# A change to a kernel

A Trainium2 kernel in raw Bass. Each change is traced through the code before it is run; then its result is given, and at the end why.

## The inputs

From the reference program:

~~~python
D_MODEL = 2048
BATCH = 1
SEQ = 256
DEPTH = 1
N_META = 16
BLOCK = 128
PAD = BLOCK - N_META
MIX_W = D_MODEL
GROUP_W = MIX_W // 4
SSM_W = GROUP_W
SSM_H = 16
SSM_G = SSM_W // SSM_H
SSM_P = 64
ML_HEADS = 4
ML_DH = GROUP_W // ML_HEADS
ML_CONV = 4
FX_HEADS = 4
FX_DH = GROUP_W // FX_HEADS
POOL_WINDOWS = (2, 4, 8, 16)
POOL_GW = GROUP_W // len(POOL_WINDOWS)
D_FF = 4 * D_MODEL
EPS = 1e-6
NEG = -1e30
IN_SPLIT = (SSM_W, GROUP_W, GROUP_W, GROUP_W, GROUP_W, ML_HEADS, ML_HEADS, GROUP_W, GROUP_W, GROUP_W, FX_HEADS, GROUP_W)
IN_COLS = sum(IN_SPLIT)
F32 = jnp.float32
_first_inputs = first_inputs
_narrow_inputs = first_inputs
DEPTH_2 = 2
MLA_HEADS = 8
MLA_NOPE_DIM = 128
MLA_ROPE_DIM = 64
MLA_V_DIM = 128
Q_LORA_RANK = 512
KV_LORA_RANK = 256
MLA_WIDTH = MLA_HEADS * MLA_V_DIM
RET_HEADS = 8
RET_QK_DIM = 128
RET_V_DIM = 128
RET_WIDTH = RET_HEADS * RET_V_DIM
RET_CHUNK = 128
MIX_WIDTH = MLA_WIDTH + RET_WIDTH
D_FF_2 = 4 * D_MODEL
Q_BLOCK = 128
def setup_inputs(seed=0):
    out = dict(first_inputs(seed))
    for name, value in second_inputs(seed + 1).items():
        if name != "x":
            out[name + "_2"] = value
    return out
def setup_inputs(seed=0):
    import zlib
    import numpy as np
    out = dict(_drawn_inputs(seed))
    spreads = {}
    factors = {'attn_norm_2': 8.0,
     'q_norm_2': 8.0,
     'kv_norm_2': 8.0,
     'w_uq_2': 4.157,
     'beta_attn_2': 64.0,
     'beta_ret_2': 8.0,
     'mlp_norm_2': 8.0,
     'final_norm_2': 7.726}
    for name, (base, spread) in spreads.items():
        noise = np.random.default_rng([zlib.crc32(name.encode()), seed]).standard_normal(out[name].shape)
        drawn = base * np.exp(spread * noise) if base else spread * noise
        out[name] = __import__('jax').numpy.asarray(drawn.astype(out[name].dtype))
    for name, factor in factors.items():
        out[name] = (out[name] * factor).astype(out[name].dtype)
    return out
~~~

## The kernel

This version passes the check below. Parts that the changes do not touch are left out, as marked.

~~~python
import math
from contextlib import ExitStack
import numpy as np
import concourse.bass as bass
from concourse import mybir
F32 = mybir.dt.float32
F32R = mybir.dt.float32r
I32 = mybir.dt.int32
ALU = mybir.AluOpType
ACT = mybir.ActivationFunctionType
AX = mybir.AxisListType
P = 128
# ... lines 13 to 36 left out
DEPTH2 = 2
W_IN2 = 4928
C_Q, C_KV, C_KR, C_RQ, C_RK, C_RV, C_RG = 0, 512, 768, 832, 1856, 2880, 3904
HEADS2 = 8
DN, DR = 128, 64
MLA_SCALE = (DN + DR) ** -0.5
RET_SCALE = 128 ** -0.5
ROPE_BASE = 10000.0
LOG_GAMMA = [math.log1p(-2.0 ** (-5 - h)) for h in range(HEADS2)]
V_PRE_MIX, V_PRE_FFN, V_LAM_RE, V_LAM_IM, V_LOG_DT, V_D, V_GLU_B, V_CONV, V_ML_G, V_POOL = (
    0, 16, 32, 48, 64, 80, 84, 92, 124, 128)
V_LAYER, V_PER_LAYER = 132, 54
V_ATTN, V_QN, V_KVN, V_BETA, V_MLP = 0, 16, 20, 22, 38
V_ALL = V_LAYER + DEPTH2 * V_PER_LAYER
N_ROW_LOADS, N_ROW_LOADS2 = 7, 1 + 6 * DEPTH2
N_SSM_LOADS = 6
M_SQUARED, M_SUMMED, M_ROOT, M_SCALED, M_TURNED, M_GAINED, M_HIGH, M_LOW = range(1, 9)
NEG = -1e30
def constants():
    t, s = np.arange(P)[:, None], np.arange(P)[None, :]
    tri = np.where(s <= t, 0.0, NEG)
    zero = np.zeros((P, P))
    select = np.zeros((P, HEADS1, P))
    for h in range(HEADS1):
        select[h, h, :] = 1.0
    q = np.arange(SEQ)[None, :]
    inv64 = np.float32(ROPE_BASE) ** (-np.arange(0, DR, 2, dtype=np.float32) / np.float32(DR))
    inv128 = np.float32(ROPE_BASE) ** (-np.arange(0, P, 2, dtype=np.float32) / np.float32(P))
    parts = dict(
        ident=np.eye(P),
        eps=np.full((P, 1), EPS),
        mask_mla=np.concatenate([tri, zero, tri], 1),
        mask_fox=np.concatenate([zero[:, :META], tri, zero[:, :META], zero, tri], 1),
        mask_ml=np.concatenate([-tri.T, zero, -tri.T], 1),
        rel=np.where(q >= t, q - t, 1e9),
        select=select.reshape(P, HEADS1 * P),
        inv=np.broadcast_to(np.concatenate([inv64, inv128])[None, :], (P, 96)),
    )
    at, place = 0, {}
    for name, a in parts.items():
        place[name] = (at, a.shape[1])
        at += a.shape[1]
    return np.concatenate(list(parts.values()), 1).astype(np.float32), place
NORM = dict(ss=1, rsr=1, tr=8, trhi=8, xt=8)
STAGES = dict(
    first_norm=dict(ss=1, rsr=1, xn=2, tr=KD, trhi=KD, xt=KD), w_in1=dict(quad=10, tile=18, evA=36),
    w_out=dict(quad=5, done=3), post=dict(sq=RT * CHUNKS, ssum=RT, ss=RT, resid=CHUNKS),
    pre_ffn=NORM, up=dict(quad=16, tile=48, uph=64, upd=64),
    pre_attn=NORM, attn=dict(quad=16, done=33, evA=18, evD=18),
    lora_norm=dict(ss=1, rsr=1, tr=3, trhi=3, xt=3), rope=dict(rope=2),
    heads=dict(tT=9, evT=8, sc=16, wr=8, dS=16, nb=8, pr=8, xp=8, pt=8, vv=16, oo=8, gn=8, evR=1, oq=8, mls=5),
    mixed=dict(grc=1, gsq=1, slu=1, ret=1, msum=1, mx=1, mla=1, tr=8, trhi=8, xt=8),
    add_o=dict(resid=CHUNKS), down=dict(quad=16, sth=128, stl=128, done=RT * CHUNKS - 2), add_ffn=dict(resid=CHUNKS))
U_STAGE, GATE_STAGE = 0, 1
PROJECTED = {0: (COL_U, T_U), 2: (COL_FQ, T_FQ), 3: (COL_FQ + 512, T_FK), 4: (COL_FQ + 1024, T_FV),
             5: (COL_MQ, T_MQ), 6: (COL_MQ + 512, T_MK), 7: (COL_PU, T_PU), 8: (COL_MQ + 1024, T_MV),
             9: (COL_MQ + 1536, T_MO)}
LAST = 9
def tiles_before(q):
    return 0 if q == 0 else 4 * (q - 1)
MIX_PANELS = [("mix", 0), ("glu", 0), ("glu", 1), ("mix", 1), ("glu", 2), ("glu", 3)] + [("mix", i) for i in (2, 3, 4, 5, 8, 6, 7, *range(9, 16))]
MIX_ORDER = (4, 5, 6, 7, 0, 1, 2, 3)
def mix_bank(r, n):
    return 4 * (n // 2) + 2 * r + n % 2
LAYER = ("pre_attn", "attn", "lora_norm", "rope", "heads", "mixed", "add_o", "pre_ffn", "up", "down", "add_ffn")
def column_groups():
    out, panel, done, ev = {}, 0, 0, 0
    for name, n, ks, widths in (("lat", 8, 2, (512, C_RQ - 512)), ("rq", 8, 2, (512, 512)), ("uq0", 2, 2, (4 * DR, 4 * DN)),
                                ("uq1", 2, 2, (4 * DR, 4 * DN)), ("kv0", 2, 1, (512, 512)), ("kv1", 2, 1, (512, 512)),
                                ("rk", 8, 2, (512, 512)), ("rv", 8, 2, (512, 512)), ("rg", 8, 2, (512, 512)),
                                ("o0", 8, 2, (512, 512)), ("o1", 8, 2, (512, 512))):
        out[name] = dict(first=panel, n=n, ks=ks, widths=widths, done=done, ev=ev)
        panel += n
        done += RT * len(widths) - 1
        ev += len(widths)
    return out
GROUP = column_groups()
PANEL_OF = [(name, i) for name, g in GROUP.items() for i in range(g["n"])]
HEAD_PANEL, OUT_PANEL, LAYER_PANELS = GROUP["rk"]["first"], GROUP["o0"]["first"], len(PANEL_OF)
def panel_width(p):
# ... lines 117 to 129 stand in the diff
SQUARED = ((0, 2), (2, 4), (4, 6), (6, 7), (7, 8))
class Steps:
    def __init__(self):
        self.n = {k: 0 for stage in STAGES.values() for k in stage}
        self.per_layer = {k: sum(STAGES[s].get(k, 0) for s in LAYER) for k in self.n}
    def stage(self, name):
        at = {}
        for k, steps in STAGES[name].items():
            n = self.n[k]
            at[k] = n
            self.n[k] = n + steps
        if "done" in at:
            at["chunks"], at["end"] = STAGES[name]["done"] + 1, 4 * self.n["quad"]
        return at
    def peek(self, name):
        n = dict(self.n)
        at = self.stage(name)
        self.n = n
        return at
    def enter(self):
        self.entry = dict(self.n)
    def leave(self):
        for k, n in self.n.items():
            assert n - self.entry[k] == self.per_layer[k], k
def build(nc, A, out, place, n_const):
    with ExitStack() as ctx:
        def sb(name, shape, dtype=F32):
            return ctx.enter_context(nc.sbuf_tensor(name, shape, dtype))
        raw = sb("raw", [P, 4, 2048])
        whi = sb("whi", [P, 2, 2048], F32R)
        wlo = sb("wlo", [P, 2, 2048], F32R)
        xT_at = -(-nc.sbuf_base // 32) * 32
        xT1 = sb("xT", [P, KD, 2, L], F32R)
        xT = xT1[:, :, :, :].rearrange("p k s t -> p (k s t)")[:, 0:KD * 2 * SEQ].rearrange(
            "p (k n) -> p k n", k=KD)
        stage_at = -(-nc.sbuf_base // 32) * 32
        stage = sb("stage", [P, 4, 2 * SEQ], F32R)
        under_xT = nc.alloc_sbuf_tensor_at("under_xT", [P, 4096], F32, offset=xT_at + 4 * KD // 2 * 2 * SEQ)
        under_stage = nc.alloc_sbuf_tensor_at("under_stage", [P, 4 * 2 * SEQ], F32, offset=stage_at)
        x = sb("x", [P, RT, D])
        big = sb("big", [P, 16384])
        small_at = -(-nc.sbuf_base // 32) * 32
        small = sb("small", [P, 2048])
        ckv = nc.alloc_sbuf_tensor_at("ckv", [P, 2, 2 * SEQ], F32R, offset=small_at)
        cst = sb("cst", [P, n_const])
        cols = sb("cols", [P, V_ALL])
        def layer_cols(layer):
            return cols[:, V_LAYER + layer * V_PER_LAYER:V_LAYER + (layer + 1) * V_PER_LAYER]
        ss = sb("ss", [P, 24])
        ss_parts = ss[:, 16:24]
        rs = sb("rs", [P, 16])
        R_ATTN, R_Q, R_KV, R_MLA, R_FFN, R_POST = 0, 2, 4, 6, 8, 10
        ps = ctx.enter_context(nc.psum_tensor("ps", [P, 8, 512], F32))
        def const(name, rows=P):
            at, n = place[name]
            return cst[0:rows, at:at + n]
        ident = const("ident")
        eps = const("eps")
        select = const("select").rearrange("p (h n) -> p h n", h=HEADS1)
        def carve(mem, at, *shape):
            n = int(np.prod(shape))
            v = mem[:, at:at + n]
            if len(shape) == 2:
                return v.rearrange("p (a b) -> p a b", a=shape[0])
            if len(shape) == 3:
                return v.rearrange("p (a b c) -> p a b c", a=shape[0], b=shape[1])
            return v
        hT = carve(big, 0, FF // P, SEQ)
        pT = carve(big, 0, 36, L)
        WORK = 36 * L
        bur, bui, st1, st2, st3, st4 = [carve(big, WORK + 2 * L * i, 2, L) for i in range(2, 8)]
        prm = carve(big, WORK + 16 * L, 15, ST)
        yT = carve(big, WORK + 16 * L + 24 * ST, UT, SEQ)
        load_b = carve(big, WORK, 2, ST, SSM_H)
        bbar = carve(big, WORK + 512, 2, ST, SSM_H)
        zb = carve(big, WORK + 1024, 2, ST, 32)
        load_c = carve(big, WORK + 2048, 2, UT, P)
        Bt = carve(small, 0, 2, UT, P)
        Ct = carve(small, 1024, 2, ST, 32)
        fox_p = carve(big, WORK, 416)
# ... lines 210 to 423 left out
        def _(pe):
# ... lines 425 to 910 left out
            for layer in range(DEPTH2):
# ... lines 912 to 1007 left out
                def between(p, pos):
# ... lines 1009 to 1017 left out
                    if q == mla_turn(0):
# ... lines 1019 to 1022 left out
                    for i in range(8):
                        if q == mla_turn(i) + MLA_SCORES:
                            head_scores(i)
                        if q == ret_turn(i) + RET_SCORES:
                            head_scores(8 + i)
                    for i in range(8):
                        if q == mla_turn(i) + MLA_PROBS:
                            prob_transposes(i)
                    for i in range(8):
                        if q == mla_turn(i) + MLA_VALUES:
                            head_values(i)
                        if q == ret_turn(i) + RET_VALUES:
# ... lines 1035 to 1190 left out
        def _(act):
# ... lines 1192 to 1543 left out
            for layer in range(DEPTH2):
# ... lines 1545 to 1641 left out
                def slot(q):
# ... lines 1643 to 1646 left out
                    for i in range(8):
                        if q == mla_turn(i) + MLA_SCORES + 1:
                            softmax(i)
                        if q == ret_turn(i) + RET_VALUES:
                            head_out(i)
                    for g, (h0, h1) in enumerate(SQUARED):
                        if q == mla_turn(h1 - 1) + MLA_VALUES + 2:
                            mla_squares(g)
                    if q == mla_turn(7) + MLA_VALUES + 4:
# ... lines 1656 to 1754 left out
        def _(dve):
# ... lines 1756 to 2285 left out
            for layer in range(DEPTH2):
# ... lines 2287 to 2328 left out
                    dve.wait_ge(sig["done"], at["done"] + GROUP[name]["done"] + 2)
                    copy(dst(1, half), psum(bank + 3, GROUP[name]["widths"][0]).rearrange("p (h n) -> p h n", h=4))\
                        .then_inc(sig["evD"], 1)
                    dve.wait_ge(sig["pan"], P0 + GROUP[name]["first"] + GROUP[name]["n"])
                    copy(dstT(4 * half + 2), psum(bank + 1).rearrange("p (h r n) -> p h r n", h=2, r=RT)).then_inc(sig["evD"], 1)
                def rope_turned():
                    dve.wait_ge(sig["tT"], heads["tT"] + 1)
                    dve.memset(krT[DR:P, 0, :], 0.0)
                    dve.memset(krT[0:DR, 1, :], 0.0)
                    for j in range(2):
                        copy(qrT[:, 2 * j:2 * j + 2, :].rearrange("p j n -> p (j n)"), psum(Y + 3 - j))
                    copy(krT[0:DR, 0, :], psum(Y, SEQ, DR))
                    copy(krT[DR:P, 1, :], psum(Y, SEQ, DR)).then_inc(sig["evR"], 1)
                def scores(i):
                    s_, bank = soft[:, i % 2, :], Y + 1
                    dve.wait_ge(sig["sc"], heads["sc"] + i + 1)
                    if 2 <= i < 10:
                        dve.wait_ge(sig["pr"], heads["pr"] + i - 1)
                    elif i >= 10:
                        dve.wait_ge(sig["vv"], heads["vv"] + i - 1)
                    if i >= 8:
                        h = i - 8
                        dve.wait_ge(sig["wr"], heads["wr"] + h + 1)
                        stt(s_[:, 0:SEQ], psum(bank, SEQ), RET_SCALE, decay[:, h % 2, :], MUL, MUL)
                        stt(s_[:, SEQ:384], psum(bank, P, at=SEQ), RET_SCALE, decay[:, h % 2, 0:P], MUL, MUL).then_inc(sig["dS"], 1)
                    else:
                        stt(s_, psum(bank, 384), -MLA_SCALE, const("mask_mla"), MUL, SUB).then_inc(sig["dS"], 1)
                        dve.drain()
                        for r, (c0, c1) in enumerate(((0, P), (P, 384))):
                            last = dve.tensor_reduce(hl[:, i, r:r + 1], s_[:, c0:c1], AX.X, ALU.min)
                        last.then_inc(sig["nb"], 1)
                def weights(m):
                    dve.wait_ge(sig["xp"], heads["xp"] + m + 1)
                    if m:
                        dve.wait_ge(sig["vv"], heads["vv"] + m)
                    copy(probT, psum(Y + 2, 384)).then_inc(sig["pt"], 1)
                    dve.reciprocal(hl[:, m, 4:4 + RT], hl[:, m, 2:2 + RT])
                def normalised(m):
                    dve.drain()
                    dve.wait_ge(sig["vv"], heads["vv"] + m + 1)
                    for r in range(RT):
                        last = ts(qn[:, r, m, :], psum(Y + 3, P, at=r * P), hl[:, m, 4 + r:5 + r], None, MUL)
                    last.then_inc(sig["oq"], 1)
                def ret_moments(h):
                    dve.wait_ge(sig["vv"], heads["vv"] + 8 + h + 1)
                    for r in range(RT):
                        last = dve.bn_stats(moments[:, 8 * r + h, :], psum(Y + 3, P, at=r * P))
                    last.then_inc(sig["gn"], 1)
                    dve.drain()
                    for r in range(RT):
                        last = dve.bn_aggr(meanvar[:, 8 * r + h, :], moments[:, 8 * r + h, :])
                    if h == 7:
                        last.then_inc(sig["grc"], 1)
                def ret_normalised():
                    dve.wait_ge(sig["gsq"], mixed["gsq"] + 1)
                    dve.reciprocal(gstat[:, 2, :], gstat[:, 2, :])
                    dve.drain()
                    dve.wait_ge(sig["oo"], heads["oo"] + 8)
                    for r in range(RT):
                        for h in range(HEADS2):
                            o = proj[:, r, C_RQ + h * P:C_RQ + (h + 1) * P]
                            ts(o, o, meanvar[:, 8 * r + h, 0:1], gstat[:, 2, 8 * r + h:8 * r + h + 1], SUB, MUL)
                def ret_gated():
                    dve.drain()
                    dve.wait_ge(sig["slu"], mixed["slu"] + 1)
                    for r in range(RT):
                        last = tt(proj[:, r, C_RQ:C_RK], proj[:, r, C_RQ:C_RK], proj[:, r, C_RG:W_IN2], MUL)
                    last.then_inc(sig["ret"], 1)
                def mla_sums():
                    dve.wait_ge(sig["mls"], heads["mls"] + len(SQUARED))
                    dve.tensor_reduce(ss[:, R_MLA:R_MLA + RT], gstat[:, 3, :].rearrange("p (r h) -> p r h", r=RT)[:, :, 0:len(SQUARED)],
                                      AX.X, ADD).then_inc(sig["msum"], 1)
                def mla_scaled():
                    dve.wait_ge(sig["mx"], mixed["mx"] + 1)
                    dve.reciprocal(rs[:, R_MLA:R_MLA + RT], rs[:, R_MLA:R_MLA + RT])
                    dve.drain()
                    for r in range(RT):
                        last = ts(qn[:, r, :, :], qn[:, r, :, :], rs[:, R_MLA + r:R_MLA + r + 1], None, MUL)
                    last.then_inc(sig["mla"], 1)
                def slot(q):
# ... lines 2409 to 2421 stand in the diff
                        if q == ret_turn(i) + RET_VALUES:
                            ret_moments(i)
                    if q == mla_turn(7) + MLA_VALUES + 3:
                        mla_sums()
                    if q == mla_turn(7) + MLA_VALUES + 5:
                        mla_scaled()
                    for b in range(4):
                        if q == mix_turn(b):
                            norm_lo(mixed, lcol[:, V_BETA:V_BETA + KD], (b,), lambda b: Y + 2)
                gains = lcol[:, V_ATTN:V_ATTN + KD]
                begun = 1 if layer else 2
                late = 0 if layer else 1
                if layer == 0:
                    norm_lo(pre, gains, (0,), lambda b: 4 + b)
                    low(0)
                    norm_lo(pre, gains, (1, 2, 3), lambda b: 4 + b)
                    for n in (2, 3):
                        for r in range(RT):
                            added(r, n)
                    dve.wait_ge(sig["lo"], P0 + 2)
                for p in range(LAYER_PANELS):
                    name, i = PANEL_OF[p]
                    end = i == GROUP[name]["n"] - 1
                    for pos in range(3):
                        if HEAD_PANEL <= p < OUT_PANEL:
                            slot(3 * (p - HEAD_PANEL) + pos)
                        if (p, pos) in FFN_TURNS:
                            norm_lo(ffn, lcol[:, V_MLP:V_MLP + KD], (FFN_TURNS[p, pos],), lambda b: Y + b)
                        if pos == 0:
                            if p == RET_MIX_TURN[0] + 1:
                                norm_lo(mixed, lcol[:, V_BETA:V_BETA + KD], (4,), lambda b: X + b - 4)
                            if p + 1 == LAYER_PANELS:
                                first_panel("up")
                            elif p + 1 >= begun:
                                low(p + 1)
                            if p == 1 and layer:
                                norm_lo(pre, gains, LAST_BANKS, lambda b: Y + b - 4)
                            if p in (2, 3) and not layer:
                                norm_lo(pre, gains, (2 * p, 2 * p + 1), lambda b: b)
                            if p == 4 + late:
                                norm_scales(pre, R_ATTN, 1)
                            if p == 9:
                                latent_scales()
                            if p == 11:
                                latents_lo()
                            if p == OUT_PANEL:
                                ret_normalised()
                            if p == OUT_PANEL + 1:
                                ret_gated()
                            if p == RET_MIX_TURN[0] + 1:
                                norm_lo(mixed, lcol[:, V_BETA:V_BETA + KD], (5, 6, 7), lambda b: X + b - 4)
                            if p == GROUP["o1"]["first"]:
                                add_half(at, at["done"] + GROUP["o0"]["done"], 0, Y, P0 + GROUP["o1"]["first"])
                        if pos == 1 and end:
                            if name == "lat":
                                rows_out(name, proj[:, 1, 0:C_RQ], X, rs[:, R_ATTN + 1:R_ATTN + 2])
                            if name == "rq":
                                rows_out(name, proj[:, 1, C_RQ:C_RK], Y, rs[:, R_ATTN + 1:R_ATTN + 2])
                            if name == "uq0":
                                latent_out(name, 0, q_rows, q_turned, X)
                            if name == "uq1":
                                latent_out(name, 1, q_rows, q_turned, Y)
                            if name == "kv0":
                                latent_out(name, 0, v_rows, k_turned, X)
                            if name == "kv1":
                                latent_out(name, 1, v_rows, k_turned, Y)
                            if name == "rk":
                                rows_out(name, proj[:, 1, C_RK:C_RV], X, rs[:, R_ATTN + 1:R_ATTN + 2])
                            if name == "rv":
                                rows_out(name, proj[:, 1, C_RV:C_RG], X, rs[:, R_ATTN + 1:R_ATTN + 2])
                            if name == "rg":
                                rows_out(name, proj[:, 1, C_RG:W_IN2], X, rs[:, R_ATTN + 1:R_ATTN + 2])
                add_half(at, at["done"] + GROUP["o1"]["done"], 1, X, P0 + LAYER_PANELS)
                def last_rows():
                    norm_lo(ffn, lcol[:, V_MLP:V_MLP + KD], LAST_BANKS, lambda b: X + b - 4)
                following = st.peek("pre_attn")
                def next_rows(u):
                    if u == 3:
                        g = layer_cols(layer + 1)[:, V_ATTN:V_ATTN + KD]
                        norm_lo(following, g, (0, 1), lambda b: Y + b)
# ... lines 2502 to 2697 left out
~~~

## The check

Each version is built for the chip and then run in the instruction-level simulator with its race detector on. The run must end, and the outputs must be finite and agree with the reference within bounds. A version can fail by a data race, a semaphore race, a deadlock, NaN or inf, wrong values, a read of memory that it has not written, or a refusal by the build. The simulator fills memory that was never written with NaN and refuses most reads of bytes that still belong to an earlier tile. The race detector takes semaphore waits and drains, with what follows from them, as order. Queue order serves between TensorE's matmuls and transposes, except in the row-tile case below; on another engine it does not order a compute instruction's write after an earlier compute instruction's read, whatever the distance. It also counts as data races, when nothing orders them, two engines on one PSUM bank and 32-partition quadrant, reads included; two matmuls from different row tiles of one tiling mode into one bank and quadrant; and two Pool instructions in which different Q7 cores both read or both write the same 16 partitions, the cores being counted from each operand's start partition. A wait on an engine's compute instruction covers its earlier compute instructions. Most reads of SBUF or PSUM bytes last written under another tensor's name are refused, padding included.

## Change 1, to the kernel above

~~~diff
--- before.py
+++ after.py
@@ -117,13 +117,13 @@
     g = GROUP[PANEL_OF[p][0]]
     return g["ks"] * sum(g["widths"])
 def mla_turn(m):
-    return 2 + 5 * m
+    return 3 + 5 * m
 def ret_turn(h):
-    return 45 + 3 * h
+    return 44 + 3 * h
 def mix_turn(b):
-    return 57 + 3 * b
-MLA_SCORES, MLA_PROBS, MLA_VALUES = 2, 5, 7
-RET_SCORES, RET_VALUES = 2, 4
+    return 59 + 3 * b
+MLA_SCORES, MLA_PROBS, MLA_VALUES = 2, 7, 12
+RET_SCORES, RET_VALUES = 3, 6
 LATENT_TURN, RET_MIX_TURN = (10, 2), (50, 2)
 FFN_TURNS = {(60, 0): 0, (60, 2): 1, (61, 1): 2, (62, 0): 3}
 FIRST_BANKS, LAST_BANKS = range(0, 4), range(4, 8)
@@ -2409,13 +2409,13 @@
                     if q == mla_turn(0):
                         rope_turned()
                     for i in range(8):
-                        if q == mla_turn(i) + MLA_PROBS:
-                            weights(i)
-                    for i in range(8):
                         if q == mla_turn(i) + MLA_SCORES:
                             scores(i)
                         if q == ret_turn(i) + RET_SCORES:
                             scores(8 + i)
+                    for i in range(8):
+                        if q == mla_turn(i) + MLA_PROBS:
+                            weights(i)
                     for i in range(8):
                         if q == mla_turn(i) + MLA_VALUES:
                             normalised(i)
~~~

### Trace

1. Hunks in order.
 - Constants: `mla_turn(m)` goes from 2+5m to 3+5m, `ret_turn(h)` from 45+3h to 44+3h, `mix_turn(b)` from 57+3b to 59+3b. `MLA_PROBS` goes 5→7, `MLA_VALUES` 7→12, `RET_SCORES` 2→3, `RET_VALUES` 4→6. These move calls on PE, ACT and DVE: PSUM banks Y+1, Y+2, Y+3; buffers `soft`, `probT`, `qn`, `hl`; semaphores sc, dS, nb, pr, xp, pt, vv, oq, gn, oo.
 - DVE `slot`: the scores loop now precedes the `weights` loop.

2. Slot range. `HEAD_PANEL` is 8+8+2+2+2+2=24 and `OUT_PANEL` is 48, so q runs 0..71.
 - MLA scores: 5,10,…,40; softmax: 6,…,41; probs: 10,…,45; values: 15,20,…,50.
 - Retention scores: 47,50,…,68; values: 50,53,…,71.
 - Squares for the last group: 52; `mla_sums`: 53; `mla_scaled`: 55; mix: 59,62,65,68.
 All calls land in range, the last at 71, so no call is dropped.

3. Does `scores(i)` overwrite `soft[:, i % 2, :]` while ACT's softmax of head i-2 still reads it? `weights(i-2)` runs at slot 5i and `scores(i)` at 5i+5, so `dve.wait_ge(sig["xp"], heads["xp"] + m + 1)` with m=i-2 has already passed on DVE. For i=2 this is slot 10 against 15. For i=8 it is `weights(6)` at 40 against 47, and for i=9 `weights(7)` at 45 against 50. Closed by the xp wait.

4. Hunk two: at slot 10, `scores(1)` now precedes `weights(0)`. On PE the scores loop also precedes `prob_transposes`, so head_scores(1) comes before prob_transposes(0). `scores(1)` needs sc 2, which PE issues first. The orders agree.

5. Does `weights(m)` hang on `dve.wait_ge(sig["vv"], heads["vv"] + m)`? For m=1, slot 15: PE issues prob_transposes(1), then head_values(0). The latter uses the probT that `weights(0)` wrote at slot 10. vv reaches 1 without help from a later DVE call. For m=7, slot 45: head_values(6) gives vv 7. No cycle here.

6. Y+3 between MLA heads. At slot 15 DVE runs `weights(1)` before `normalised(0)`, so pt 2 no longer implies that Y+3 has been read. head_values(1) at slot 20 would need oq. Its wait is in a part left out; this stays open and is not decided.

7. Slot 50, where the two value streams meet: `mla_turn(7) + MLA_VALUES` = 38+12 = 50, and `ret_turn(0) + RET_VALUES` = 44+6 = 50. Previously these were 44 and 49. The shared loop is `for i in range(8):`, testing MLA head i and then retention head i. At i=0 the retention test is true; the MLA test for head 7 is true only at i=7. So retention head 0 runs before MLA head 7.

8. DVE at slot 50: `ret_moments(0)` first executes `dve.wait_ge(sig["vv"], heads["vv"] + 8 + h + 1)`, which is vv ≥ base+9. `normalised(7)`, which gives oq 8, comes after it in the queue. Base+9 requires both retention head 0's values and head_values(7) to have completed.

9. PE at slot 50: the same loop shape, `if q == mla_turn(i) + MLA_VALUES: head_values(i)` and then `if q == ret_turn(i) + RET_VALUES:`. The retention body is left out, but its place in the loop is printed. Retention head 0's values precede head_values(7). Before them vv stands at base+7, from heads 0..6 (head 6 at slot 45).

10. Can both complete before DVE moves? Both results go to Y+3: `normalised` reads `psum(Y + 3, P, at=r * P)` and `ret_moments` reads the same slices. Retention head 0's values should follow the eviction of MLA head 7, that is oq base+8. That increment is `normalised(7)`, queued behind `ret_moments(0)`, which waits for vv base+9. PE therefore waits for DVE and DVE for PE. If instead the second product waits for the first to be read (gn 1), gn is raised by the `bn_stats` after the same vv wait, and the cycle is the same.

11. Could PE lack any such wait? Then head_values(7) overwrites Y+3 before `ret_moments(0)` reads it, so the moments of head 0 are those of MLA head 7. ACT's `head_out(0)`, also at slot 50, may touch that bank beside PE. That would give a race or wrong values. The exact PE wait is left out, but no guard makes the order work.

12. Remaining places. `mla_sums` at 53 and `mla_scaled` at 55 follow the squares at 52 and precede mix at 59. `scores(9)`, also at slot 50, precedes these calls on DVE and waits only for pr base+8, given after slot 41. `scores(10)` comes at 53, past the block.

13. Forecast: the reversed pair at slot 50 is certain on every schedule. Most likely the run stops, with DVE at vv base+9 and PE at the reuse of Y+3. A race on Y+3 is the weaker alternative, if the unseen PE code relied on dS or pt for that order, in which case step 6 would bite earlier.

Verdict before the run: it deadlocks (chance of passing: 4 in 100).

### Result

The version deadlocked.

~~~text
DeadlockException: Deadlock detected!
simulate(): machine quiescent with 10 timeline(s) still parked — deadlock:
  Core 0: DVE waits for PE, PE waits for DVE.
  The program has branches, so an instruction said to be still to come may never run.
  Core 0: DVE is stuck at I-16493 (BNStats, kernel.py:2375): vv (Sem200) is 7 and must be >= 9. PE I-6452 (Matmult, kernel.py:993) would add 1, but comes 3 instructions after I-6449, where PE is stuck; 24 more instructions would add to it.
  Core 0: PE is stuck at I-6449 (EventSemaphore, just before kernel.py:991): oq (Sem239) is 7 and must be >= 8. DVE I-16501 (TensorScalarPtr, kernel.py:2370) would add 1, but comes 7 instructions after I-16493, where DVE is stuck; 8 more instructions would add to it.
  Core 0: ACT is stuck at I-13319 (TensorCopy, kernel.py:1619): gn (Sem136) is 0 and must be >= 1. DVE I-16494 (BNStats, kernel.py:2375) would add 1, but comes 1 instruction after I-16493, where DVE is stuck; 15 more instructions would add to it.
  Core 0: PL is stuck at I-18651 (TensorTensor, kernel.py:2619): evA (Sem118) is 52 and must be >= 56. ACT I-13397 (Activation, kernel.py:1568) would add 1, but comes 50 instructions after I-13319, where ACT is stuck; 19 mo
~~~

## Trying a fix

Steps 7 to 10 found this fault, and their deciding points hold: DVE stands at `ret_moments(0)` with vv 7 of 9, and PE at the Y+3 reuse with oq 7 of 8. ACT at gn 0 of 1 follows. `MLA_VALUES` at 12 sets it off; the values of head 7 need a slot before 50.

~~~diff
--- before.py
+++ after.py
@@ -123,5 +123,5 @@
 def mix_turn(b):
     return 59 + 3 * b
-MLA_SCORES, MLA_PROBS, MLA_VALUES = 2, 7, 12
+MLA_SCORES, MLA_PROBS, MLA_VALUES = 2, 7, 11
 RET_SCORES, RET_VALUES = 3, 6
 LATENT_TURN, RET_MIX_TURN = (10, 2), (50, 2)
~~~

With 11, MLA values fall at 14, 19, up to 49, so head 7 precedes retention head 0 at 50 on PE and DVE. `normalised(m)` again precedes `weights(m + 1)`. Squares move to 51, sums to 52 and scaling to 54, all before mix at 59. The remaining risk is the left-out code: the last retention values at 71 now follow the rg eviction at slot 70, and a bank reuse may have relied on the old order. Chance of passing: 73 in 100.

The patched version passed the check.

The run confirms that queuing MLA head 7 at slot 49, ahead of retention head 0 at 50, ends the deadlock in the simulator; the patched version was not run on a chip. It cures the fault and adds no wait. It gives up one slot of the `MLA_VALUES` shift, and with it the order of `weights(m + 1)` before `normalised(m)`. The loop swap was not tested alone. The risk over bank reuse was a guess at left-out lines; the check found no fault there.

## Why change 1 failed

The deciding rule comes from code and message: vv counts the MLA heads and then the retention heads, oq counts the MLA heads alone, and PE holds retention head 0 until every MLA head is counted in oq, so both queues must hold the calls in that order. Before the change slots 44 and 49 kept them apart. A chip would hang too (not run): the Trainium skill's page on debugging hangs names an unsatisfiable set of semaphore waits as a cause.

The trace in hindsight. The forecast was right, and by the real cause, decided by steps 7 to 10.

Step 12 is false in saying `scores(9)` "waits only for pr base+8". It also waits for sc at base+10 and, with h = 1, for wr at base+2. The verdict is untouched.

Step 10 inferred PE's oq wait, whose line is left out; the message confirms it, so the unguarded case in step 11 falls away. On step 6, the patched version puts `normalised(0)` at slot 14 and `weights(1)` at slot 15, so its pass says nothing of the reverse order.

To carry over. When turn offsets of two interleaved head streams are changed, compute the slot of the last item of one stream and the first of the other. Where the cumulative semaphore targets count the first stream before the second, and the producer holds the second's first item until the first's last item is counted as read, that last item must come first in every queue concerned: in an earlier slot or, if the slots coincide, earlier by the order inside the shared loop.
